# A change to a kernel

A Trainium2 kernel in Tile. Each change is traced through the code before it is run; then its result is given, and at the end why.

## The inputs

From the reference program:

~~~python
D_MODEL = 1024
BATCH = 1
SEQ = 512
DEPTH = 2
GRID_W = 64
CTX_LEN = 256
N_MIXERS = 2
N_ATTN_LAYERS = (DEPTH + 1) // 2
N_SSM_LAYERS = DEPTH // 2
EPS = 1e-6
HEAD_DIM = 64
N_HEADS = D_MODEL // HEAD_DIM
N_KV_HEADS = N_HEADS // 4
Q_PER_KV = N_HEADS // N_KV_HEADS
Q_DIM = N_HEADS * HEAD_DIM
QKV_DIM = (N_HEADS + 2 * N_KV_HEADS) * HEAD_DIM
WINDOW = 128
BLOCK = 128
ROPE_FREQS = HEAD_DIM // 4
ROPE_BASE = 10000.0
D_INNER = 2 * D_MODEL
SSM_HEAD_DIM = 64
SSM_HEADS = D_INNER // SSM_HEAD_DIM
SSM_GROUPS = 8
HEADS_PER_GROUP = SSM_HEADS // SSM_GROUPS
D_STATE = 128
D_CONV = 3
CHUNK = 128
CONV_DIM = D_INNER + 2 * SSM_GROUPS * D_STATE
IN_PROJ_DIM = D_INNER + CONV_DIM + 2 * SSM_HEADS
D_FF = ((8 * D_MODEL // 3 + 255) // 256) * 256
kernel_name = "hybrid_swa_ssd_diffusion_trunk"
F32 = jnp.float32
_drawn_inputs = setup_inputs
def setup_inputs(seed: int = 0) -> dict:
    key = jax.random.key(seed)
    ks = jax.random.split(key, 24)
    nrm = lambda k, shape, s: jax.random.normal(k, shape, F32) * s
    dt_init = jnp.exp(jax.random.uniform(ks[16], (N_SSM_LAYERS, 2, SSM_HEADS), F32,
                                         minval=math.log(1e-3), maxval=math.log(1e-1)))
    return {
        "x": nrm(ks[0], (BATCH, SEQ, D_MODEL), 1.0),
        "c": nrm(ks[1], (BATCH, D_MODEL), 1.0),
        "ctx": nrm(ks[2], (BATCH, CTX_LEN, D_MODEL), 1.0),
        "c_ctx": nrm(ks[3], (D_MODEL,), 1.0),
        "ada_w": nrm(ks[4], (DEPTH, D_MODEL, 6 * D_MODEL), 0.5 * D_MODEL ** -0.5),
        "ada_b": nrm(ks[5], (DEPTH, 6 * D_MODEL), 0.01),
        "norm_mix_g": 1.0 + nrm(ks[6], (DEPTH, D_MODEL), 0.05),
        "norm_ffn_g": 1.0 + nrm(ks[7], (DEPTH, D_MODEL), 0.05),
        "attn_w_qkv": nrm(ks[8], (N_ATTN_LAYERS, D_MODEL, QKV_DIM), D_MODEL ** -0.5),
        "attn_w_o": nrm(ks[9], (N_ATTN_LAYERS, Q_DIM, D_MODEL), Q_DIM ** -0.5),
        "attn_sinks": nrm(ks[10], (N_ATTN_LAYERS, N_HEADS), 1.0),
        "ssm_w_in": nrm(ks[11], (N_SSM_LAYERS, D_MODEL, IN_PROJ_DIM), D_MODEL ** -0.5),
        "ssm_conv_w": nrm(ks[12], (N_SSM_LAYERS, D_CONV, CONV_DIM), D_CONV ** -0.5),
        "ssm_conv_b": nrm(ks[13], (N_SSM_LAYERS, CONV_DIM), 0.01),
        "ssm_dt_bias": dt_init + jnp.log(-jnp.expm1(-dt_init)),
        "ssm_A_log": jnp.log(jax.random.uniform(ks[14], (N_SSM_LAYERS, 2, SSM_HEADS), F32, minval=1.0, maxval=16.0)),
        "ssm_D": 1.0 + nrm(ks[15], (N_SSM_LAYERS, SSM_HEADS), 0.1),
        "ssm_norm_g": 1.0 + nrm(ks[17], (N_SSM_LAYERS, D_INNER), 0.05),
        "ssm_w_out": nrm(ks[18], (N_SSM_LAYERS, D_INNER, D_MODEL), D_INNER ** -0.5),
        "ffn_w_gate": nrm(ks[19], (DEPTH, D_MODEL, D_FF), D_MODEL ** -0.5),
        "ffn_w_up": nrm(ks[20], (DEPTH, D_MODEL, D_FF), D_MODEL ** -0.5),
        "ffn_w_down": nrm(ks[21], (DEPTH, D_FF, D_MODEL), D_FF ** -0.5),
        "final_norm_g": 1.0 + nrm(ks[22], (D_MODEL,), 0.05),
    }
def setup_inputs(seed=0):
    import zlib
    import numpy as np
    out = dict(_drawn_inputs(seed))
    spreads = {}
    factors = {'ada_b': 3.406,
     'norm_mix_g': 2.797,
     'attn_sinks': 64.0,
     'ssm_conv_b': 8.0,
     'ssm_D': 44.944,
     'ssm_norm_g': 3.928}
    for name, (base, spread) in spreads.items():
        noise = np.random.default_rng([zlib.crc32(name.encode()), seed]).standard_normal(out[name].shape)
        drawn = base * np.exp(spread * noise) if base else spread * noise
        out[name] = __import__('jax').numpy.asarray(drawn.astype(out[name].dtype))
    for name, factor in factors.items():
        out[name] = (out[name] * factor).astype(out[name].dtype)
    return out
~~~

## The kernel

This version passes the check below. Parts that the changes do not touch are left out, as marked.

~~~python
from contextlib import ExitStack
import numpy as np
import concourse.bass as bass
import concourse.tile as tile
from concourse import mybir
from concourse._compat import with_exitstack
F32 = mybir.dt.float32
F32R = mybir.dt.float32r
AF = mybir.ActivationFunctionType
ALU = mybir.AluOpType
AX = mybir.AxisListType
PSUM = bass.MemoryType.PSUM
P = 128
D = 1024
KT = D // P
L = 512
NL = L // P
C = 256
NC_ = C // P
NT = NL + NC_
# ... lines 21 to 24 left out
DIN = 2048
G = 8
def shape_consts():
    p = np.arange(P)[:, None]
    f = np.arange(P)[None, :]
    ident = (p == f).astype(np.float32)
    tri = [(p <= f), (p >= f), (p > f), (p < f), (p >= 0) & (f >= 0)]
    ssm = np.concatenate([t.astype(np.float32) for t in tri] + [np.where(p <= f, 0.0, NEG), np.where(p >= f, 0.0, NEG)],
                         axis=1).astype(np.float32)
# ... lines 34 to 41 stand in the diff
    ang = np.stack([row, col], axis=-1)[:, :, None].astype(np.float32) * inv
# ... lines 43 to 49 stand in the diff
        self.nc, self.raw, self.pool = nc, raw, pool
        self.n = 0
    def load(self, ap):
        t = self.raw.tile([P, 1024], F32, tag="raw", name=f"raw{self.n}")
        self.n += 1
        s = ap.shape
        self.nc.sync.dma_start(out=t[:, : s[1] * s[2]].rearrange("p (a b) -> p a b", a=s[1]) if s[1] > 1 else t[:, : s[2]],
                               in_=ap if s[1] > 1 else ap[:, 0, :])
        return t
    def split(self, ap, gain=None):
        nc = self.nc
        t = self.load(ap)
        n = ap.shape[1] * ap.shape[2]
        hi = self.pool.tile([P, 1024], F32R, tag="whi", name=f"whi{self.n}")
        lo = self.pool.tile([P, 1024], F32R, tag="wlo", name=f"wlo{self.n}")
        if gain is None:
            nc.scalar.copy(out=hi[:, :n], in_=t[:, :n])
            nc.vector.tensor_tensor(out=lo[:, :n], in0=t[:, :n], in1=hi[:, :n].bitcast(F32), op=ALU.subtract)
        else:
            m = n // ap.shape[1]
            for i in range(ap.shape[1]):
                sl = slice(i * m, (i + 1) * m)
                g = gain[:, i:i + 1]
                nc.scalar.activation(out=hi[:, sl], in_=t[:, sl], func=AF.Copy, scale=g)
                nc.vector.scalar_tensor_tensor(out=lo[:, sl], in0=t[:, sl], scalar=g, in1=hi[:, sl].bitcast(F32),
                                               op0=ALU.mult, op1=ALU.subtract)
        return hi, lo
@with_exitstack
def kernel_body(ctx: ExitStack, tc: tile.TileContext, x, c, ctx_in, c_ctx, ada_w, ada_b,
                      norm_mix_g, norm_ffn_g, w_qkv, w_o, sinks, w_in, conv_w, conv_b, dt_bias,
                      A_log, ssm_D, ssm_norm_g, w_out, ffn_gate, ffn_up, ffn_down, final_g,
                      base_c, att_c, ssm_c, out, dbg=None):
    nc = tc.nc
    dbg = dbg or {}
    xs = [x[0, t * P:(t + 1) * P, :] for t in range(NL)] + [ctx_in[0, t * P:(t + 1) * P, :] for t in range(NC_)]
    cp = ctx.enter_context(tc.tile_pool(name="cp", bufs=1))
    raw = ctx.enter_context(tc.tile_pool(name="raw", bufs=4))
    small = ctx.enter_context(tc.tile_pool(name="small", bufs=4))
    dram = ctx.enter_context(tc.tile_pool(name="dram", bufs=1, space=bass.MemoryType.DRAM))
    def mm3(ps, ah, al, bh, bl, start, stop):
        nc.tensor.matmul(ps, lhsT=ah, rhs=bh, start=start, stop=False)
        nc.tensor.matmul(ps, lhsT=ah, rhs=bl, start=False, stop=False)
        nc.tensor.matmul(ps, lhsT=al, rhs=bh, start=False, stop=stop)
    ident = cp.tile([P, P], F32, name="ident")
# ... lines 94 to 96 left out
    negsink = cp.tile([P, 16], F32, name="negsink")
    sinkb = cp.tile([P, 16], F32, name="sinkb")
    cs = cp.tile([P, KT, 32], F32, name="cs")
    vecA = cp.tile([P, 64], F32, name="vecA")
    vecB = cp.tile([P, P], F32, name="vecB")
# ... lines 102 to 105 left out
    with tc.tile_pool(name="init", bufs=1) as ip, tc.tile_pool(name="initp", bufs=1, space=PSUM) as ipp:
# ... lines 107 to 119 left out
        tp = ipp.tile([P, 512], F32, name="tpA")
        nc.tensor.transpose(tp[:, 0:64], rowsA, ident[0:64, 0:64])
        nc.vector.tensor_copy(out=vecA, in_=tp[:, 0:64])
        nc.scalar.activation(out=cs[:, :, 0:2], in_=tp[:, 48:64].rearrange("p (v k) -> p k v", v=2), func=AF.Silu)
        tq = ipp.tile([P, 512], F32, name="tpB")
        nc.tensor.transpose(tq[:, 0:128], rowsB, ident)
        nc.tensor.transpose(tq[:, 128:256], rowsC, ident)
        nc.vector.tensor_copy(out=vecB, in_=tq[:, 0:128])
        nc.vector.tensor_copy(out=vecC, in_=tq[:, 128:256])
        nc.vector.tensor_scalar(out=negsink, in0=sinkb, scalar1=-1.0, scalar2=None, op0=ALU.mult)
    gmix = [vecA[:, 8 * i:8 * i + 8] for i in range(2)]
    gffn = [vecA[:, 16 + 8 * i:24 + 8 * i] for i in range(2)]
    gssm = vecA[:, 32:48]
    conv_bias = vecB[:, 96:128]
    conv_taps = [vecC[:, 32 * i:32 * i + 32] for i in range(3)]
# ... lines 135 to 172 stand in the diff
        nc.gpsimd.tensor_scalar(out=ss, in0=ss, scalar1=1.0 / n, scalar2=EPS, op0=ALU.mult, op1=ALU.add)
# ... lines 174 to 180 stand in the diff
        for hf in range(2):
            ps = pp.tile([P, 512], F32, tag="tr", name=f"ntr_{name}_{hf}")
            full = tmp.tile([P, 512], F32, tag="nfull", name=f"nfull_{name}_{hf}", bufs=bufs)
            for q in range(4):
                k = 4 * hf + q
# ... lines 186 to 193 stand in the diff
                                    op=ALU.subtract)
    es_w = ExitStack()
    wp = es_w.enter_context(tc.tile_pool(name="wA", bufs=8, reuse_waits="tile"))
    W.pool = wp
    es_o = ExitStack()
    hp = es_o.enter_context(tc.tile_pool(name="hA", bufs=NT, reuse_waits="tile"))
    es_a = ExitStack()
    atp = es_a.enter_context(tc.tile_pool(name="att", bufs=1, reuse_waits="tile"))
# ... lines 202 to 232 stand in the diff
            wh, wl = units[k // 2]
# ... lines 234 to 241 stand in the diff
        t2 = a2.tile([P, 512], F32, tag="rope2", name=f"rp2_{name}", bufs=1)
        nc.vector.tensor_tensor(out=t1[:, :n].rearrange("p (h f) -> p h f", h=nh), in0=ps[:, :n].rearrange("p (h f) -> p h f", h=nh),
                                in1=rope_c[:, t:t + 1, :].broadcast_to([P, nh, 64]), op=ALU.mult)
        v4 = lambda ap: ap.rearrange("p (h a s f) -> p h a s f", h=nh, a=2, s=2)
        sv = rope_s[:, t, :].rearrange("p (a s f) -> p a s f", a=2, s=2)
        for s in range(2):
            nc.vector.tensor_tensor(out=v4(t2[:, :n])[:, :, :, s, :], in0=v4(ps[:, :n])[:, :, :, 1 - s, :],
                                    in1=sv[:, :, s, :].unsqueeze(1).broadcast_to([P, nh, 2, 16]), op=ALU.mult)
        nc.gpsimd.tensor_tensor(out=t1[:, :n], in0=t1[:, :n], in1=t2[:, :n], op=ALU.add)
        return t1[:, :n]
    es_e.close()
    late = es_a.enter_context(tc.tile_pool(name="late", bufs=2, reuse_waits="tile"))
# ... lines 254 to 262 stand in the diff
        nc.scalar.copy(out=v[:, :, 0, :], in_=pv)
        nc.vector.tensor_tensor(out=v[:, :, 1, :], in0=pv, in1=v[:, :, 0, :].bitcast(F32), op=ALU.subtract)
        if t < NL:
            kf = rope(ps, t, 4, f"k{t}")
# ... lines 267 to 273 stand in the diff
        for i, dst in enumerate((kth, ktl)):
            tp = pt.tile([P, 512], F32R, tag="t", name=f"ktp_{t}_{i}")
# ... lines 276 to 287 stand in the diff
        for i in range(2):
            tp = pt.tile([P, 512], F32R, tag="t", name=f"qtp_{t}_{b}_{i}")
            for r in range(4):
                nc.tensor.transpose(tp[:, r * P:(r + 1) * P], q[:, 4 * i + r], identr)
# ... lines 292 to 380 stand in the diff
    gp = ctx.enter_context(tc.tile_pool(name="gate", bufs=1, side="right", reuse_waits="tile"))
    hc = es_h.enter_context(tc.tile_pool(name="hC", bufs=1, side="right", reuse_waits="tile"))
    es_b = ExitStack()
    tb = es_b.enter_context(tc.tile_pool(name="tB", bufs=2, reuse_waits="tile"))
    pB = es_b.enter_context(tc.tile_pool(name="pB", bufs=4, space=PSUM, reuse_waits="tile"))
    x_mid = dram.tile([NT, P, D], F32, name="x_mid")
    def h_tiles(name, ctx_too=True):
        r = [hr.tile([P, KT, L], F32R, tag="lat_hi", name=f"{name}_lh"), hr.tile([P, KT, L], F32R, tag="lat_lo", name=f"{name}_ll")]
        if ctx_too:
            r += [hc.tile([P, KT, C], F32R, tag="ctx_hi", name=f"{name}_ch"), hc.tile([P, KT, C], F32R, tag="ctx_lo", name=f"{name}_cl")]
# ... lines 391 to 403 left out
    def add_gated(xt, ps, gate, hf, tmp, name, bufs=2):
        sl = slice(hf * 512, hf * 512 + 512)
# ... lines 406 to 410 left out
    wo = [[W.split(w_o[0][kk * 256:(kk + 1) * 256, hf * 512:(hf + 1) * 512].rearrange("(k p) n -> p k n", p=P))
           for kk in range(4)] for hf in range(2)]
    tr_b = PP(pB, "tr")
    for t in range(NT):
        v = 0 if t < NL else 1
        xt = tb.tile([P, D], F32, tag="x1", name=f"x1_{t}")
        nc.scalar.dma_start(out=xt, in_=xs[t])
        for hf in range(2):
            ps = pB.tile([P, 512], F32, tag="g", name=f"wo_{t}_{hf}")
            for k in range(KT):
                wh, wl = wo[hf][k // 2]
                sl = slice((k % 2) * 512, (k % 2) * 512 + 512)
                mm3(ps, oh[t][:, k, :], ol[t][:, k, :], wh[:, sl], wl[:, sl], k == 0, k == KT - 1)
# ... lines 424 to 430 stand in the diff
    es_b.close()
    es_o.close()
    if dbg.get("stop") == "xa":
        es_h.close(); es_w.close()
        return
    def ffn(layer, h, xt, gate, es, sections, between):
        nt = len(xt)
        n = nt * P
        ap_ = es.enter_context(tc.tile_pool(name=f"act{layer}", bufs=5, reuse_waits="tile"))
        tf = es.enter_context(tc.tile_pool(name=f"tF{layer}", bufs=2, reuse_waits="tile"))
        pf = es.enter_context(tc.tile_pool(name=f"pF{layer}", bufs=1, space=PSUM, reuse_waits="tile"))
        def up_proj(m):
            cols = slice(m * P, (m + 1) * P)
            sg = tf.tile([P, n], F32, tag="sg", name=f"sg_{layer}_{m}", bufs=1)
            ah = ap_.tile([P, n], F32R, tag="ah", name=f"ah_{layer}_{m}")
            al = ap_.tile([P, n], F32R, tag="al", name=f"al_{layer}_{m}")
            pc = pf.tile([P, 512], F32, tag="c", name=f"pc_{layer}_{m}") if nt > NL else None
            for i, w in enumerate((ffn_gate, ffn_up)):
                wh, wl = W.split(w[layer][:, cols].rearrange("(k p) n -> p k n", p=P))
                wh, wl = wh.rearrange("p (k n) -> p k n", k=KT), wl.rearrange("p (k n) -> p k n", k=KT)
                pl_ = pf.tile([P, 512], F32, tag="gu", name=f"pl_{layer}_{m}_{i}", bufs=2)
                for k in range(KT):
                    mm3(pl_, wh[:, k, :], wl[:, k, :], h[0][:, k, :], h[1][:, k, :], k == 0, k == KT - 1)
                parts = [(pl_, slice(0, L))]
                if nt > NL:
                    pcs = pc[:, i * C:(i + 1) * C]
                    for k in range(KT):
                        mm3(pcs, wh[:, k, :], wl[:, k, :], h[2][:, k, :], h[3][:, k, :], k == 0, k == KT - 1)
                    parts.append((pcs, slice(L, L + C)))
                for ps, sl in parts:
                    if i == 0:
                        nc.scalar.activation(out=sg[:, sl], in_=ps, func=AF.Silu)
                    else:
                        nc.vector.tensor_tensor(out=sg[:, sl], in0=ps, in1=sg[:, sl], op=ALU.mult)
            nc.scalar.copy(out=ah, in_=sg)
            nc.gpsimd.tensor_tensor(out=al, in0=sg, in1=ah.bitcast(F32), op=ALU.subtract)
            return ah, al
        m0 = 0
# ... lines 469 to 475 stand in the diff
                    ps = pf.tile([P, 512], F32, tag="d", name=f"pd_{layer}_{si}_{t}_{hf}", bufs=2)
                    for i in range(size):
# ... lines 478 to 484 stand in the diff
    xt = []
    for t in range(NT):
# ... lines 487 to 505 stand in the diff
        for t in range(NT):
            nc.sync.dma_start(out=dbg["xb"][t], in_=xt[t])
    if dbg.get("stop") == "xb":
        es_f.close(); es_x.close(); es_w.close(); es_h.close()
        return
    hD = h_tiles("hD")
    for t in range(NT):
# ... lines 513 to 519 stand in the diff
    es_s = ExitStack()
    ws = es_s.enter_context(tc.tile_pool(name="wS", bufs=4, reuse_waits="tile"))
    W.pool = ws
    sc = es_s.enter_context(tc.tile_pool(name="sc", bufs=1, reuse_waits="tile"))
    pS = es_s.enter_context(tc.tile_pool(name="pS", bufs=2, space=PSUM, reuse_waits="tile"))
    y_mid = dram.tile([NL, P, DIN], F32, name="y_mid")
    scst = sc.tile([P, 7 * P], F32, name="scst")
    nc.scalar.dma_start(out=scst, in_=ssm_c)
    tri = [scst[:, i * P:(i + 1) * P] for i in range(5)]
    smask = [scst[:, (5 + i) * P:(6 + i) * P] for i in range(2)]
    row2 = sc.tile([P, 64], F32R, name="row2")
    nc.vector.tensor_tensor(out=row2, in0=ident[:, 0:64], in1=ident[:, 64:128], op=ALU.add)
# ... lines 532 to 545 left out
    with tc.tile_pool(name="dtp", bufs=1, reuse_waits="tile") as dp:
        wh, wl = W.split(w_in[0][:, 6144:6208].rearrange("(k p) n -> p k n", p=P))
# ... lines 548 to 553 left out
        tp = pS.tile([P, 512], F32, tag="t", name="dtT", bufs=1)
# ... lines 555 to 566 left out
        nc.vector.reciprocal(out=w, in_=w)
# ... lines 568 to 583 left out
        nc.scalar.copy(out=cum, in_=pcv)
# ... lines 585 to 605 left out
        nc.scalar.copy(out=cums[0:64, :], in_=ct[0:64, :])
        nc.vector.tensor_tensor(out=cums[64:128, :], in0=ct[0:64, :], in1=cums[0:64, :].bitcast(F32), op=ALU.subtract)
    sp = es_s.enter_context(tc.tile_pool(name="sp", bufs=2, reuse_waits="tile"))
    def fm_unit(c0):
        wh, wl = W.split(w_in[0][:, c0:c0 + P].rearrange("(k p) n -> p k n", p=P))
# ... lines 611 to 614 left out
        ps = pS.tile([P, 512], F32, tag="g", name=name)
# ... lines 616 to 627 left out
        r["xt"] = sp.tile([P, NL, 256], F32, tag="xt", name=f"xt_{g}", bufs=1)
# ... lines 629 to 633 left out
        r["C"] = sp.tile([P, L], F32, tag="C", name=f"C_{g}")
# ... lines 635 to 688 left out
        mh, ml = [], []
# ... lines 690 to 750 left out
            a = sp.tile([P, NL, P], F32R, tag="mh", name=f"mh_{g}_{h}", bufs=4)
# ... lines 752 to 763 left out
            nc.tensor.matmul(po, lhsT=r["C"][:, t * P:(t + 1) * P], rhs=H[:, t].rearrange("p d f -> p (d f)"), start=True, stop=True)
# ... lines 765 to 773 left out
            nc.gpsimd.tensor_tensor(out=xd, in0=r["xt"][:, t, :].rearrange("p (h f) -> p h f", h=4), in1=bc64(dskip[:, hd]), op=ALU.mult)
# ... lines 775 to 787 left out
        nxt = project(g + 1) if g + 1 < G else (None, [])
# ... lines 789 to 799 left out
    if dbg.get("stop") == "ym":
        with tc.tile_pool(name="dbgp", bufs=2) as q_:
# ... lines 802 to 807 left out
    xp = es_o.enter_context(tc.tile_pool(name="xres1", bufs=1, reuse_waits="tile"))
    es_w = ExitStack()
    wo_ = es_w.enter_context(tc.tile_pool(name="wO", bufs=8, reuse_waits="tile"))
    W.pool = wo_
    es_y = ExitStack()
    yp = es_y.enter_context(tc.tile_pool(name="yT", bufs=1, reuse_waits="tile"))
    ty = es_y.enter_context(tc.tile_pool(name="tY", bufs=2, reuse_waits="tile"))
    pO = es_y.enter_context(tc.tile_pool(name="pO", bufs=4, space=PSUM, reuse_waits="tile"))
    KO = DIN // P
    yh, yl = [], []
    for t in range(NL):
        a = yp.tile([P, KO, P], F32R, name=f"yh_{t}")
        b = yp.tile([P, KO, P], F32R, name=f"yl_{t}")
        for q in range(4):
# ... lines 822 to 824 left out
            tp = pO.tile([P, 512], F32, tag="tr", name=f"yT_{t}_{q}")
# ... lines 826 to 828 left out
            tv = tp.rearrange("p (k n) -> p k n", k=4)
# ... lines 830 to 834 left out
    xt = []
    for t in range(NL):
        xt.append(xp.tile([P, D], F32, name=f"xs_{t}"))
        nc.scalar.dma_start(out=xt[t], in_=x_mid[t])
    hF = h_tiles("hF", False)
    for hf in range(2):
        units = [W.split(w_out[0][kk * 256:(kk + 1) * 256, hf * 512:(hf + 1) * 512].rearrange("(k p) n -> p k n", p=P),
                         gain=gssm[:, 2 * kk:2 * kk + 2]) for kk in range(8)]
        for t in range(NL):
            ps = pO.tile([P, 512], F32, tag="g", name=f"so_{t}_{hf}")
            for k in range(KO):
                wh, wl = units[k // 2]
                sl = slice((k % 2) * 512, (k % 2) * 512 + 512)
                mm3(ps, yh[t][:, k, :], yl[t][:, k, :], wh[:, sl], wl[:, sl], k == 0, k == KO - 1)
# ... lines 849 to 862 stand in the diff
        nc.vector.scalar_tensor_tensor(out=o, in0=xt[t], scalar=rr, in1=fg, op0=ALU.mult, op1=ALU.mult)
        nc.sync.dma_start(out=out[0, t * P:(t + 1) * P, :], in_=o)
    es_f.close()
    es_w.close()
    es_o.close()
_INS = ['x', 'c', 'ctx', 'c_ctx', 'ada_w', 'ada_b', 'norm_mix_g', 'norm_ffn_g', 'attn_w_qkv', 'attn_w_o', 'attn_sinks',
        'ssm_w_in', 'ssm_conv_w', 'ssm_conv_b', 'ssm_dt_bias', 'ssm_A_log', 'ssm_D', 'ssm_norm_g', 'ssm_w_out',
        'ffn_w_gate', 'ffn_w_up', 'ffn_w_down', 'final_norm_g']
def kernel(**inputs):
# ... lines 872 to 875 left out
    named = [(n, np.ascontiguousarray(inputs[n])) for n in _INS]
    named += list(zip(("const_base", "const_att", "const_ssm"), shape_consts()))
    for name, a in named:
        arrays[f"in_{name}_dram"] = a
        args.append(nc.dram_tensor(f"in_{name}_dram", a.shape, mybir.dt.from_np(a.dtype), kind="ExternalInput").ap())
    args.append(nc.dram_tensor("out_0_dram", (1, L, D), F32, kind="ExternalOutput").ap())
# ... lines 882 to 885 left out
~~~

## The check

Each version is built for the chip and then run in the instruction-level simulator with its race detector on. The run must end, and the outputs must be finite and agree with the reference within bounds. A version can fail by a data race, a semaphore race, a deadlock, NaN or inf, wrong values, a read of memory that it has not written, or a refusal by the build. The simulator fills memory that was never written with NaN and refuses most reads of bytes that still belong to an earlier tile. Tile gives a tile its slot at its first write; tiles of one tag take their slots in the order in which the code first writes them, while other ready work may be reordered; a deadlock over slots is found when the kernel is built. The race detector takes semaphore waits and drains, with what follows from them, as order. Queue order serves between TensorE's matmuls and transposes, except in the row-tile case below; on another engine it does not order a compute instruction's write after an earlier compute instruction's read, whatever the distance. It also counts as data races, when nothing orders them, two engines on one PSUM bank and 32-partition quadrant, reads included; two matmuls from different row tiles of one tiling mode into one bank and quadrant; and two Pool instructions in which different Q7 cores both read or both write the same 16 partitions, the cores being counted from each operand's start partition. A wait on an engine's compute instruction covers its earlier compute instructions. Most reads of SBUF or PSUM bytes last written under another tensor's name are refused, padding included.

## Change 1, to the kernel above

~~~diff
--- before.py
+++ after.py
@@ -34,8 +34,7 @@
     zero = np.zeros((P, P), np.float32)
     prev = np.where(f >= p, 0.0, NEG).astype(np.float32)
     nxt = np.where(f <= p, 0.0, NEG).astype(np.float32)
-    mask_x = np.concatenate([zero, zero, prev, zero, nxt], axis=1)
-    mask_y = np.concatenate([zero, zero, zero, nxt], axis=1)
+    mask = np.concatenate([zero, zero, prev, zero, nxt, zero], axis=1)
     pos = np.arange(L, dtype=np.float32)
     row, col = np.floor(pos / 64).astype(np.float32), (pos % 64).astype(np.float32)
     inv = (np.float32(10000.0) ** (-np.arange(16, dtype=np.float32) / np.float32(16))).astype(np.float32)
@@ -43,7 +42,7 @@
     cos, sin = np.cos(ang).astype(np.float32), np.sin(ang).astype(np.float32)
     rc = np.stack([cos, cos], axis=2).reshape(NL, P, 64).transpose(1, 0, 2).reshape(P, NL * 64)
     rs = np.stack([-sin, sin], axis=2).reshape(NL, P, 64).transpose(1, 0, 2).reshape(P, NL * 64)
-    att = np.concatenate([mask_x, mask_y, rc, rs], axis=1)
+    att = np.concatenate([mask, rc, rs], axis=1)
     return ident, att, ssm
 class Weights:
     def __init__(self, nc, raw, pool):
@@ -135,38 +134,43 @@
     W = Weights(nc, raw, None)
     adat = ctx.enter_context(tc.tile_pool(name="adat", bufs=1))
     gates = {(i, j): dram.tile([2, D], F32, name=f"gate_{i}_{j}") for i in range(2) for j in (2, 5)}
-    def ada(layer, j, pp, gain=None):
-        ps = pp.tile([P, 512], F32, tag="ada", name=f"ada_{layer}_{j}")
-        for k in range(KT):
-            r = W.load(ada_w[layer, k * P:(k + 1) * P, j * D:(j + 1) * D].unsqueeze(1))
-            for ch in range(2):
-                g = 2 * (k % 2) + ch
-                nc.tensor.matmul(ps[32 * g:32 * g + 32, :], lhsT=cs[:, k, :], rhs=r[:, ch * 512:(ch + 1) * 512],
-                                 start=k < 2, stop=k >= KT - 2)
-        sb = adat.tile([P, 512], F32, tag="adasb", name=f"adasb_{layer}_{j}")
+    mod = {(i, j): cp.tile([P, 2, 8], F32, name=f"mod_{i}_{j}") for i in range(2) for j in range(6)}
+    mod_gain = {(i, 1): gmix[i] for i in range(2)} | {(i, 4): gffn[i] for i in range(2)}
+    def ada_chunk(layer, ja, jb, ch, pp):
+        nm = f"{layer}_{ja}_{ch}"
+        ps = pp.tile([P, 512], F32, tag="ada", name=f"ada_{nm}")
+        for u in range(KT // 2):
+            r = raw.tile([P, 1024], F32, tag="raw", name=f"raw_{nm}_{u}")
+            src = ada_w[layer, u * 256:(u + 1) * 256, :].rearrange("(k p) (j n) -> p k j n", p=P, j=6)
+            for i, j in enumerate((ja, jb)):
+                nc.sync.dma_start(out=r.rearrange("p (k j n) -> p k j n", k=2, j=2)[:, :, i, :], in_=src[:, :, j, ch * 256:(ch + 1) * 256])
+            for kk in range(2):
+                k = 2 * u + kk
+                g = k % 4
+                nc.tensor.matmul(ps[32 * g:32 * g + 32, :], lhsT=cs[:, k, :], rhs=r[:, kk * 512:(kk + 1) * 512],
+                                 start=k < 4, stop=k >= 4)
+        sb = adat.tile([P, 512], F32, tag="adasb", name=f"adasb_{nm}")
         nc.vector.tensor_copy(out=sb, in_=ps)
-        tp = pp.tile([P, 512], F32, tag="ada", name=f"adat_{layer}_{j}")
+        tp = pp.tile([P, 512], F32, tag="ada", name=f"adat_{nm}")
         for q in range(4):
             nc.tensor.transpose(tp[:, q * P:(q + 1) * P], sb[:, q * P:(q + 1) * P], ident)
-        tv = tp.rearrange("p (q g s) -> p g q s", q=4, g=4)[:, :, :, 0:2]
-        bias = vecB[:, 48 * layer + 8 * j:48 * layer + 8 * j + 8]
-        mt = cp.tile([P, 2, 8], F32, name=f"mod_{layer}_{j}")
-        m = mt.rearrange("p v k -> p k v")
-        for ch in range(2):
-            mh = m[:, 4 * ch:4 * ch + 4]
-            nc.vector.tensor_tensor(out=mh, in0=tv[:, 2 + ch],
-                                    in1=bias[:, 4 * ch:4 * ch + 4].unsqueeze(2).broadcast_to([P, 4, 2]), op=ALU.add)
-            nc.vector.tensor_tensor(out=mh, in0=tv[:, ch], in1=mh, op=ALU.add)
-        if gain is not None:
-            nc.vector.scalar_tensor_tensor(out=m, in0=m, scalar=1.0, in1=gain.unsqueeze(2).broadcast_to([P, 8, 2]),
-                                           op0=ALU.add, op1=ALU.mult)
-        if j in (2, 5):
-            tg = pp.tile([P, 512], F32, tag="ada", name=f"adag_{layer}_{j}")
-            nc.tensor.transpose(tg[0:16, 0:P], mt.rearrange("p v k -> p (v k)"), ident)
-            rows = adat.tile([16, P], F32, tag="adar", name=f"adar_{layer}_{j}")
-            nc.vector.tensor_copy(out=rows, in_=tg[0:16, 0:P])
-            nc.scalar.dma_start(out=gates[layer, j].rearrange("v (k p) -> (v k) p", p=P), in_=rows)
-        return m
+        part = small.tile([P, 4, 2], F32, tag="adap", name=f"adap_{nm}")
+        nc.vector.tensor_reduce(out=part, in_=tp.rearrange("p (q g s) -> p q s g", q=4, g=4)[:, :, 0:2, :], axis=AX.X, op=ALU.add)
+        for i, j in enumerate((ja, jb)):
+            m = mod[layer, j][:, :, 2 * ch:2 * ch + 2].rearrange("p v k -> p k v")
+            bias = vecB[:, 48 * layer + 8 * j + 2 * ch:48 * layer + 8 * j + 2 * ch + 2]
+            nc.vector.tensor_tensor(out=m, in0=part[:, 2 * i:2 * i + 2], in1=bias.unsqueeze(2).broadcast_to([P, 2, 2]), op=ALU.add)
+            gain = mod_gain.get((layer, j))
+            if gain is not None:
+                nc.vector.scalar_tensor_tensor(out=m, in0=m, scalar=1.0,
+                                               in1=gain[:, 2 * ch:2 * ch + 2].unsqueeze(2).broadcast_to([P, 2, 2]),
+                                               op0=ALU.add, op1=ALU.mult)
+            if j in (2, 5) and ch == 3:
+                tg = pp.tile([P, 512], F32, tag="ada", name=f"adag_{nm}_{j}")
+                nc.tensor.transpose(tg[0:16, 0:P], mod[layer, j].rearrange("p v k -> p (v k)"), ident)
+                rows = adat.tile([16, P], F32, tag="adar", name=f"adar_{nm}_{j}")
+                nc.vector.tensor_copy(out=rows, in_=tg[0:16, 0:P])
+                nc.scalar.dma_start(out=gates[layer, j].rearrange("v (k p) -> (v k) p", p=P), in_=rows)
     def rms(xt, junk, n, name):
         ss = small.tile([P, 1], F32, tag="ss", name=f"ss_{name}")
         nc.scalar.activation(out=junk, in_=xt, func=AF.Square, accum_out=ss)
@@ -174,7 +178,12 @@
         r = small.tile([P, 1], F32, tag="rstd", name=f"rstd_{name}")
         nc.gpsimd.tensor_tensor(out=r, in0=ss, in1=half, op=ALU.pow)
         return r
-    def norm_mod(xt, v, s, b, dh, dl, tmp, pp, name, bufs=2):
+    def affine(out_, in_, s, b, act):
+        if act:
+            nc.scalar.activation(out=out_, in_=in_, func=AF.Identity, scale=s, bias=b)
+        else:
+            nc.vector.tensor_scalar(out=out_, in0=in_, scalar1=s, scalar2=b, op0=ALU.mult, op1=ALU.add)
+    def norm_mod(xt, v, layer, j, dh, dl, tmp, pp, name, bufs=2):
         xn = tmp.tile([P, D], F32, tag="xn", name=f"xn_{name}", bufs=bufs)
         r = rms(xt, xn, D, name)
         nc.vector.tensor_scalar(out=xn, in0=xt, scalar1=r, scalar2=None, op0=ALU.mult)
@@ -186,8 +195,8 @@
                 nc.tensor.transpose(ps[:, q * P:(q + 1) * P], xn[:, k * P:(k + 1) * P], ident)
             for q in range(4):
                 k = 4 * hf + q
-                nc.vector.tensor_scalar(out=full[:, q * P:(q + 1) * P], in0=ps[:, q * P:(q + 1) * P],
-                                        scalar1=s[:, k, v:v + 1], scalar2=b[:, k, v:v + 1], op0=ALU.mult, op1=ALU.add)
+                affine(full[:, q * P:(q + 1) * P], ps[:, q * P:(q + 1) * P], mod[layer, j + 1][:, v, k:k + 1], mod[layer, j][:, v, k:k + 1],
+                       q % 2 == 1)
             fv = full.rearrange("p (k t) -> p k t", k=4)
             nc.scalar.copy(out=dh[:, 4 * hf:4 * hf + 4, :], in_=fv)
             nc.vector.tensor_tensor(out=dl[:, 4 * hf:4 * hf + 4, :], in0=fv, in1=dh[:, 4 * hf:4 * hf + 4, :].bitcast(F32),
@@ -202,31 +211,67 @@
     a2 = es_a.enter_context(tc.tile_pool(name="att2", bufs=2, reuse_waits="tile"))
     es_e = ExitStack()
     early = es_e.enter_context(tc.tile_pool(name="early", bufs=2, reuse_waits="tile"))
-    pg = es_a.enter_context(tc.tile_pool(name="pgA", bufs=2, space=PSUM, reuse_waits="tile"))
-    psS = es_a.enter_context(tc.tile_pool(name="psS", bufs=2, space=PSUM, reuse_waits="tile"))
     pt = es_a.enter_context(tc.tile_pool(name="ptA", bufs=2, space=PSUM, reuse_waits="tile"))
-    acst = atp.tile([P, 640 + 512 + 512], F32, name="acst")
-    mask_x, mask_y = acst[:, 0:640], acst[:, 640:1152]
-    rope_c = acst[:, 1152:1408].rearrange("p (t f) -> p t f", t=NL)
-    rope_s = acst[:, 1408:1664].rearrange("p (t f) -> p t f", t=NL)
+    es_k = ExitStack()
+    pk = es_k.enter_context(tc.tile_pool(name="pkA", bufs=1, space=PSUM, reuse_waits="tile"))
     class PP:
         def __init__(self, pool, tag):
             self.pool, self.tag = pool, tag
         def tile(self, shape, dt, tag=None, name=None):
             return self.pool.tile(shape, dt, tag=self.tag, name=name)
-    gemm_ps, tr_ps = PP(pg, "g"), PP(pt, "t")
-    s1 = ada(0, 1, gemm_ps, gmix[0])
-    b1 = ada(0, 0, gemm_ps)
-    nc.sync.dma_start(out=acst, in_=att_c)
-    hh, hl = [], []
-    order = [4, 5, 0, 1, 2, 3]
-    hh, hl = [None] * NT, [None] * NT
-    for t in order:
+    tr_ps = PP(pt, "t")
+    def col_unit(w, kk, c0):
+        return W.split(w[kk * 256:(kk + 1) * 256, c0:c0 + 512].rearrange("(k p) n -> p k n", p=P))
+    def col_units(w, c0):
+        return [col_unit(w, kk, c0) for kk in range(4)]
+    acst = atp.tile([P, 768 + 512], F32, name="acst")
+    mask = acst[:, 0:768].rearrange("p (a n) -> p a n", a=2)
+    rope_c = acst[:, 768:1024].rearrange("p (t f) -> p t f", t=NL)
+    rope_s = acst[:, 1024:1280].rearrange("p (t f) -> p t f", t=NL)
+    pairs = [(4, 5), (0, 1), (2, 3)]
+    xn, hh, hl, kvp = {}, {}, {}, {}
+    def load_x(t):
         xt = early.tile([P, D], F32, tag="xt", name=f"xt0_{t}")
-        nc.scalar.dma_start(out=xt, in_=xs[t])
+        nc.sync.dma_start(out=xt, in_=xs[t])
+        xn[t] = early.tile([P, D], F32, name=f"xn0_{t}", bufs=1)
+        r = rms(xt, xn[t], D, f"l0_{t}")
+        nc.vector.tensor_scalar(out=xn[t], in0=xt, scalar1=r, scalar2=None, op0=ALU.mult)
         hh[t] = hp.tile([P, KT, P], F32R, tag="hi", name=f"h0hi_{t}")
         hl[t] = hp.tile([P, KT, P], F32R, tag="lo", name=f"h0lo_{t}")
-        norm_mod(xt, 0 if t < NL else 1, s1, b1, hh[t], hl[t], early, tr_ps, f"l0_{t}")
+        kvp[t] = pk.tile([P, 512], F32, name=f"kvp_{t}")
+    kv = []
+    for ch in range(4):
+        ada_chunk(0, 0, 1, ch, tr_ps)
+        if ch == 0:
+            for p_ in pairs:
+                for t in p_:
+                    load_x(t)
+        kv.append(col_unit(w_qkv[0], ch, 1024))
+        if ch == 3:
+            nc.sync.dma_start(out=acst, in_=att_c)
+        for ta, tb_ in pairs:
+            v = 0 if ta < NL else 1
+            ps = pt.tile([P, 512], F32, tag="t", name=f"ntr0_{ch}_{ta}")
+            pv = ps.rearrange("p (a k n) -> p k a n", a=2, k=2)
+            full = early.tile([P, 2, 2, P], F32, tag="nfull", name=f"nfull0_{ch}_{ta}")
+            for i, t in enumerate((ta, tb_)):
+                for kk in range(2):
+                    k = 2 * ch + kk
+                    nc.tensor.transpose(pv[:, kk, i, :], xn[t][:, k * P:(k + 1) * P], ident)
+            for kk in range(2):
+                k = 2 * ch + kk
+                affine(full[:, :, kk, :], pv[:, kk], mod[0, 1][:, v, k:k + 1], mod[0, 0][:, v, k:k + 1], kk == 1)
+            for i, t in enumerate((ta, tb_)):
+                sl = slice(2 * ch, 2 * ch + 2)
+                nc.scalar.copy(out=hh[t][:, sl, :], in_=full[:, i])
+                nc.vector.tensor_tensor(out=hl[t][:, sl, :], in0=full[:, i], in1=hh[t][:, sl, :].bitcast(F32), op=ALU.subtract)
+        for p_ in pairs:
+            for t in p_:
+                for kk in range(2):
+                    k = 2 * ch + kk
+                    wh, wl = kv[ch]
+                    sl = slice(kk * 512, kk * 512 + 512)
+                    mm3(kvp[t], hh[t][:, k, :], hl[t][:, k, :], wh[:, sl], wl[:, sl], k == 0, k == KT - 1)
     def gemm_tok(t, units, name):
         ps = pg.tile([P, 512], F32, tag="g", name=name)
         for k in range(KT):
@@ -234,8 +279,6 @@
             sl = slice((k % 2) * 512, (k % 2) * 512 + 512)
             mm3(ps, hh[t][:, k, :], hl[t][:, k, :], wh[:, sl], wl[:, sl], k == 0, k == KT - 1)
         return ps
-    def col_units(w, c0):
-        return [W.split(w[kk * 256:(kk + 1) * 256, c0:c0 + 512].rearrange("(k p) n -> p k n", p=P)) for kk in range(4)]
     def rope(ps, t, nh, name):
         n = nh * 64
         t1 = a2.tile([P, 512], F32, tag="rope1", name=f"rp1_{name}", bufs=1)
@@ -254,9 +297,8 @@
     kth = atp.tile([P, 4, L + C], F32R, name="kth")
     ktl = atp.tile([P, 4, L + C], F32R, name="ktl")
     vhl = [None] * NT
-    kv = col_units(w_qkv[0], 1024)
-    for t in order:
-        ps = gemm_tok(t, kv, f"kv_{t}")
+    for t in (4, 5, 0, 1, 2, 3):
+        ps = kvp[t]
         v = atp.tile([P, 4, 2, 64], F32R, name=f"vhl_{t}")
         vhl[t] = v
         pv = ps[:, 256:512].rearrange("p (g d) -> p g d", g=4)
@@ -267,7 +309,7 @@
         else:
             kf = ps[:, 0:256]
         kf = kf.rearrange("p (g d) -> p g d", g=4).unsqueeze(2).broadcast_to([P, 4, 2, 64])
-        kk = a2.tile([P, 2, 4, 2, 64], F32R, tag="qhl", name=f"kk_{t}")
+        kk = a2.tile([P, 2, 4, 2, 64], F32R, tag="qhl", name=f"kk_{t}", bufs=1)
         nc.scalar.copy(out=kk[:, 0], in_=kf)
         nc.vector.tensor_tensor(out=kk[:, 1], in0=kf, in1=kk[:, 0].bitcast(F32), op=ALU.subtract)
         k0 = (t - NL) * P if t >= NL else C + t * P
@@ -276,12 +318,15 @@
             for g in range(4):
                 nc.tensor.transpose(tp[:, g * P:(g + 1) * P], kk[:, i, g], identr)
             nc.scalar.copy(out=dst[:, :, k0:k0 + P], in_=tp.rearrange("p (g k) -> p g k", g=4).bitcast(F32))
+    es_k.close()
+    pg = es_a.enter_context(tc.tile_pool(name="pgA", bufs=2, space=PSUM, reuse_waits="tile"))
+    psS = es_a.enter_context(tc.tile_pool(name="psS", bufs=2, space=PSUM, reuse_waits="tile"))
     qT = {}
     def q_tile(t, b, units):
         ps = gemm_tok(t, units, f"q_{t}_{b}")
         qf = rope(ps, t, 8, f"q{t}_{b}") if t < NL else ps[:, :]
         qf = qf.rearrange("p (h d) -> p h d", h=8)
-        q = a2.tile([P, 8, 2, 64], F32R, tag="qhl", name=f"qhl_{t}_{b}")
+        q = a2.tile([P, 8, 2, 64], F32R, tag="qhl", name=f"qhl_{t}_{b}", bufs=1)
         nc.scalar.copy(out=q[:, :, 0, :], in_=qf)
         nc.vector.tensor_tensor(out=q[:, :, 1, :], in0=qf, in1=q[:, :, 0, :].bitcast(F32), op=ALU.subtract)
         o = late.tile([P, 8, P], F32R, tag="qT", name=f"qT_{t}_{b}")
@@ -292,89 +337,96 @@
             nc.scalar.copy(out=o[:, 4 * i:4 * i + 4, :], in_=tp.rearrange("p (g k) -> p g k", g=4).bitcast(F32))
         qT[t, b] = o
     oh, ol = [None] * NT, [None] * NT
-    def attend(t, b):
-        q = qT.pop((t, b))
-        if b == 0:
+    pend = {}
+    def scores(t, b, gg):
+        q = qT[t, b]
+        g = 2 * b + gg
+        nm = f"{t}_{g}"
+        k_lo, k_hi = max(0, t - 1), min(NL - 1, t + 1)
+        keys = [NL, NL + 1] + (list(range(k_lo, k_hi + 1)) if t < NL else [])
+        n = len(keys) * P
+        pr = [late.tile([P, 2, 640], F32, tag="pr", name=f"pr_{nm}_{i}", bufs=4) for i in range(2)]
+        mx = small.tile([P, 4], F32, tag="mx", name=f"mx_{nm}")
+        den = small.tile([P, 4], F32, tag="den", name=f"den_{nm}")
+        for r in range(4):
+            S = psS.tile([P, 1024], F32, tag="S", name=f"S_{nm}_{r}")
+            pv = pr[r // 2][:, r % 2, :n]
+            for i, kk in enumerate((kth, ktl)):
+                nc.tensor.matmul(S[:, 256:512], lhsT=q[:, 4 * gg + r, :], rhs=kk[:, g, 0:C], start=i == 0, stop=i == 1)
+                if t < NL:
+                    nc.tensor.matmul(S[:, 512:512 + n - C], lhsT=q[:, 4 * gg + r, :],
+                                     rhs=kk[:, g, C + k_lo * P:C + (k_hi + 1) * P], start=i == 0, stop=i == 1)
+            sv = S[:, 256:256 + n]
+            if t < NL:
+                mk = acst[:, 0:n]
+                if t == 0:
+                    mk = mask[:, :, 0:256]
+                    sv, pv = sv.rearrange("p (a n) -> p a n", a=2), pv.rearrange("p (a n) -> p a n", a=2)
+                nc.vector.tensor_tensor_reduce(out=pv, in0=sv, in1=mk, scale=1.0, scalar=-3e38,
+                                               op0=ALU.add, op1=ALU.max, accum_out=mx[:, r:r + 1])
+            else:
+                nc.vector.tensor_reduce(out=mx[:, r:r + 1], in_=sv, axis=AX.X, op=ALU.max)
+                nc.scalar.copy(out=pv, in_=sv)
+        nm4 = small.tile([P, 4], F32, tag="nm4", name=f"nm4_{nm}")
+        ns = negsink[:, 4 * g:4 * g + 4]
+        nc.vector.scalar_tensor_tensor(out=nm4, in0=mx, scalar=-0.125, in1=ns, op0=ALU.mult, op1=ALU.min)
+        es = small.tile([P, 4], F32, tag="es", name=f"es_{nm}")
+        nc.gpsimd.tensor_tensor(out=es, in0=nm4, in1=sinkb[:, 4 * g:4 * g + 4], op=ALU.add)
+        nc.scalar.activation(out=es, in_=es, func=AF.Exp)
+        for r in range(4):
+            pv = pr[r // 2][:, r % 2, :n]
+            nc.scalar.activation(out=pv, in_=pv, func=AF.Exp, bias=nm4[:, r:r + 1], scale=0.125, accum_out=den[:, r:r + 1])
+        rin = small.tile([P, 4], F32, tag="rin", name=f"rin_{nm}")
+        nc.vector.tensor_tensor(out=den, in0=den, in1=es, op=ALU.add)
+        nc.vector.reciprocal(out=rin, in_=den)
+        for r in range(4):
+            pv = pr[r // 2][:, r % 2, :n]
+            nc.vector.tensor_scalar(out=pv, in0=pv, scalar1=rin[:, r:r + 1], scalar2=None, op0=ALU.mult)
+        pend[t, b, gg] = (keys, pr)
+    def values(t, b, gg):
+        keys, pr = pend.pop((t, b, gg))
+        g = 2 * b + gg
+        nm = f"{t}_{g}"
+        if g == 0:
             oh[t] = hp.tile([P, KT, P], F32R, tag="hi", name=f"ohi_{t}")
             ol[t] = hp.tile([P, KT, P], F32R, tag="lo", name=f"olo_{t}")
-        if t < NL:
-            k_lo, k_hi = max(0, t - 1), min(NL - 1, t + 1)
-            keys = [(NL, 0), (NL + 1, P)] + [(i, C + i * P) for i in range(k_lo, k_hi + 1)]
-        else:
-            keys = [(NL, 0), (NL + 1, P)]
-        n = len(keys) * P
-        for gg in range(2):
-            g = 2 * b + gg
-            nm = f"{t}_{g}"
-            pr = [late.tile([P, 2, 640], F32, tag="pr", name=f"pr_{nm}_{i}", bufs=3) for i in range(2)]
-            mx = small.tile([P, 4], F32, tag="mx", name=f"mx_{nm}")
-            den = small.tile([P, 4], F32, tag="den", name=f"den_{nm}")
-            srcs = []
+        po = pg.tile([P, 512], F32, tag="g", name=f"po_{nm}")
+        for ki, kt in enumerate(keys):
+            tp = pt.tile([P, 512], F32, tag="t", name=f"ptp_{nm}_{ki}")
             for r in range(4):
-                S = psS.tile([P, 1024], F32, tag="S", name=f"S_{nm}_{r}")
-                for i, kk in enumerate((kth, ktl)):
-                    nc.tensor.matmul(S[:, 256:512], lhsT=q[:, 4 * gg + r, :], rhs=kk[:, g, 0:C], start=i == 0, stop=i == 1)
-                    if t < NL:
-                        nc.tensor.matmul(S[:, 512:512 + n - C], lhsT=q[:, 4 * gg + r, :],
-                                         rhs=kk[:, g, C + k_lo * P:C + (k_hi + 1) * P], start=i == 0, stop=i == 1)
-                sv = S[:, 256:256 + n]
-                if t < NL:
-                    mask = mask_y if t == 0 else mask_x[:, :n]
-                    nc.vector.tensor_tensor_reduce(out=pr[r // 2][:, r % 2, :n], in0=sv, in1=mask, scale=1.0, scalar=-3e38,
-                                                   op0=ALU.add, op1=ALU.max, accum_out=mx[:, r:r + 1])
-                else:
-                    nc.vector.tensor_reduce(out=mx[:, r:r + 1], in_=sv, axis=AX.X, op=ALU.max)
-                    nc.scalar.copy(out=pr[r // 2][:, r % 2, :n], in_=sv)
-            nm4 = small.tile([P, 4], F32, tag="nm4", name=f"nm4_{nm}")
-            ns = negsink[:, 4 * g:4 * g + 4]
-            nc.vector.scalar_tensor_tensor(out=nm4, in0=mx, scalar=-0.125, in1=ns, op0=ALU.mult, op1=ALU.min)
-            es = small.tile([P, 4], F32, tag="es", name=f"es_{nm}")
-            nc.gpsimd.tensor_tensor(out=es, in0=nm4, in1=sinkb[:, 4 * g:4 * g + 4], op=ALU.add)
-            nc.scalar.activation(out=es, in_=es, func=AF.Exp)
-            for r in range(4):
-                nc.scalar.activation(out=pr[r // 2][:, r % 2, :n], in_=pr[r // 2][:, r % 2, :n], func=AF.Exp, bias=nm4[:, r:r + 1], scale=0.125,
-                                     accum_out=den[:, r:r + 1])
-            rin = small.tile([P, 4], F32, tag="rin", name=f"rin_{nm}")
-            nc.vector.tensor_tensor(out=den, in0=den, in1=es, op=ALU.add)
-            nc.vector.reciprocal(out=rin, in_=den)
-            for r in range(4):
-                nc.vector.tensor_scalar(out=pr[r // 2][:, r % 2, :n], in0=pr[r // 2][:, r % 2, :n], scalar1=rin[:, r:r + 1], scalar2=None, op0=ALU.mult)
-            po = pg.tile([P, 512], F32, tag="g", name=f"po_{nm}")
-            for ki, (kt, _) in enumerate(keys):
-                tp = pt.tile([P, 512], F32, tag="t", name=f"ptp_{nm}_{ki}")
-                for r in range(4):
-                    nc.tensor.transpose(tp[:, r * P:(r + 1) * P], pr[r // 2][:, r % 2, ki * P:(ki + 1) * P], ident)
-                ph = late.tile([P, 512], F32R, tag="ph", name=f"ph_{nm}_{ki}")
-                pl = late.tile([P, 512], F32R, tag="pl", name=f"pl_{nm}_{ki}")
-                nc.scalar.copy(out=ph, in_=tp)
-                nc.vector.tensor_tensor(out=pl, in0=tp, in1=ph.bitcast(F32), op=ALU.subtract)
-                vv = vhl[kt][:, g].rearrange("p s d -> p (s d)")
-                nc.tensor.matmul(po, lhsT=vv, rhs=ph, start=ki == 0, stop=False)
-                nc.tensor.matmul(po, lhsT=vv, rhs=pl, start=False, stop=ki == len(keys) - 1)
-            pov = po.rearrange("p (a e q) -> p a e q", a=2, e=2)
-            of = late.tile([P, 2, P], F32, tag="of", name=f"of_{nm}", bufs=1)
-            nc.scalar.copy(out=of[0:64], in_=pov[64:128, :, 0, :])
-            nc.scalar.copy(out=of[64:128], in_=pov[0:64, :, 1, :])
-            nc.vector.tensor_tensor(out=of[0:64], in0=pov[0:64, :, 0, :], in1=of[0:64], op=ALU.add)
-            nc.vector.tensor_tensor(out=of[64:128], in0=pov[64:128, :, 1, :], in1=of[64:128], op=ALU.add)
-            nc.scalar.copy(out=oh[t][:, 2 * g:2 * g + 2, :], in_=of)
-            nc.gpsimd.tensor_tensor(out=ol[t][:, 2 * g:2 * g + 2, :], in0=of, in1=oh[t][:, 2 * g:2 * g + 2, :].bitcast(F32),
-                                    op=ALU.subtract)
-    qw0 = col_units(w_qkv[0], 0)
-    torder = [0, 1, 2, 3, 4, 5]
-    q_tile(0, 0, qw0)
-    for i, t in enumerate(torder):
-        if i + 1 < NT:
-            q_tile(torder[i + 1], 0, qw0)
-        if i == 0:
-            qw1 = col_units(w_qkv[0], 512)
-            ada(0, 2, gemm_ps)
-            s2 = ada(0, 4, gemm_ps, gffn[0])
-            b2 = ada(0, 3, gemm_ps)
-            ada(0, 5, gemm_ps)
-        q_tile(t, 1, qw1)
-        attend(t, 0)
-        attend(t, 1)
+                nc.tensor.transpose(tp[:, r * P:(r + 1) * P], pr[r // 2][:, r % 2, ki * P:(ki + 1) * P], ident)
+            ph = late.tile([P, 512], F32R, tag="ph", name=f"ph_{nm}_{ki}")
+            pl = late.tile([P, 512], F32R, tag="pl", name=f"pl_{nm}_{ki}")
+            nc.scalar.copy(out=ph, in_=tp)
+            nc.vector.tensor_tensor(out=pl, in0=tp, in1=ph.bitcast(F32), op=ALU.subtract)
+            vv = vhl[kt][:, g].rearrange("p s d -> p (s d)")
+            nc.tensor.matmul(po, lhsT=vv, rhs=ph, start=ki == 0, stop=False)
+            nc.tensor.matmul(po, lhsT=vv, rhs=pl, start=False, stop=ki == len(keys) - 1)
+        pov = po.rearrange("p (a e q) -> p a e q", a=2, e=2)
+        of = late.tile([P, 2, P], F32, tag="of", name=f"of_{nm}", bufs=1)
+        nc.scalar.copy(out=of[0:64], in_=pov[64:128, :, 0, :])
+        nc.scalar.copy(out=of[64:128], in_=pov[0:64, :, 1, :])
+        nc.vector.tensor_tensor(out=of[0:64], in0=pov[0:64, :, 0, :], in1=of[0:64], op=ALU.add)
+        nc.vector.tensor_tensor(out=of[64:128], in0=pov[64:128, :, 1, :], in1=of[64:128], op=ALU.add)
+        nc.scalar.copy(out=oh[t][:, 2 * g:2 * g + 2, :], in_=of)
+        nc.gpsimd.tensor_tensor(out=ol[t][:, 2 * g:2 * g + 2, :], in0=of, in1=oh[t][:, 2 * g:2 * g + 2, :].bitcast(F32),
+                                op=ALU.subtract)
+    qw = [col_units(w_qkv[0], 0), col_units(w_qkv[0], 512)]
+    work = [(t, b) for t in (4, 5, 0, 1, 2, 3) for b in range(2)]
+    seq = [(t, b, gg) for t, b in work for gg in range(2)]
+    chunks = [(0, 3, 4, ch) for ch in range(4)] + [(0, 2, 5, ch) for ch in range(4)]
+    q_tile(*work[0], qw[0])
+    q_tile(*work[1], qw[1])
+    scores(*seq[0])
+    for i in range(len(seq)):
+        if i + 1 < len(seq):
+            scores(*seq[i + 1])
+        values(*seq[i])
+        if i % 2 == 1 and i // 2 + 2 < len(work):
+            t, b = work[i // 2 + 2]
+            q_tile(t, b, qw[b])
+        if i % 2 == 1 and i >= 5 and chunks:
+            ada_chunk(*chunks.pop(0), tr_ps)
     es_a.close()
     es_h = ExitStack()
     hr = ctx.enter_context(tc.tile_pool(name="hR", bufs=1, side="right", reuse_waits="tile"))
@@ -424,7 +476,7 @@
             add_gated(xt, ps, G1[v], hf, tb, f"o_{t}_{hf}")
         nc.scalar.dma_start(out=x_mid[t], in_=xt)
         dh, dl = h_slice(h2, t)
-        norm_mod(xt, v, s2, b2, dh, dl, tb, tr_b, f"l0f_{t}", bufs=1)
+        norm_mod(xt, v, 0, 3, dh, dl, tb, tr_b, f"l0f_{t}", bufs=1)
     if "xa" in dbg:
         for t in range(NT):
             nc.sync.dma_start(out=dbg["xa"][t], in_=x_mid[t])
@@ -469,7 +521,10 @@
         for si, size in enumerate(sections):
             ms = range(m0, m0 + size)
             m0 += size
-            acts = [up_proj(m) for m in ms]
+            acts = []
+            for m in ms:
+                acts.append(up_proj(m))
+                between(m, pf)
             wd = [W.split(ffn_down[layer][m * P:(m + 1) * P, :].unsqueeze(1)) for m in ms]
             for t in range(nt):
                 for hf in range(2):
@@ -478,7 +533,6 @@
                         mm3(ps, acts[i][0][:, t * P:(t + 1) * P], acts[i][1][:, t * P:(t + 1) * P],
                             wd[i][0][:, hf * 512:(hf + 1) * 512], wd[i][1][:, hf * 512:(hf + 1) * 512], i == 0, i == size - 1)
                     add_gated(xt[t], ps, gate[0 if t < NL else 1], hf, tf, f"d_{layer}_{si}_{t}_{hf}")
-            between(si, pf)
         return tf, pf
     es_x = ExitStack()
     xp = es_x.enter_context(tc.tile_pool(name="xres", bufs=1, reuse_waits="tile"))
@@ -487,19 +541,10 @@
         xt.append(xp.tile([P, D], F32, name=f"xr_{t}"))
         nc.scalar.dma_start(out=xt[t], in_=x_mid[t])
     G2 = load_gate(0, 5, 2)
-    mods = {}
-    def ada_between(si, pp):
-        if si == 0:
-            mods["s1"] = ada(1, 1, pp, gmix[1])
-        elif si == 1:
-            mods["b1"] = ada(1, 0, pp)
-        elif si == 2:
-            ada(1, 2, pp)
-        elif si == 3:
-            mods["s2"] = ada(1, 4, pp, gffn[1])
-        elif si == 4:
-            mods["b2"] = ada(1, 3, pp)
-            ada(1, 5, pp)
+    chunks = [(1, 0, 1, ch) for ch in range(4)] + [(1, 2, 5, ch) for ch in range(4)] + [(1, 3, 4, ch) for ch in range(4)]
+    def ada_between(m, pp):
+        if (m % 2 == 0 or m == 3) and chunks:
+            ada_chunk(*chunks.pop(0), pp)
     es_f = ExitStack()
     tf, pf = ffn(0, h2, xt, G2, es_f, [4, 4, 4, 4, 4, 2], ada_between)
     if "xb" in dbg:
@@ -513,7 +558,7 @@
         if t < NL:
             nc.scalar.dma_start(out=x_mid[t], in_=xt[t])
         dh, dl = h_slice(hD, t)
-        norm_mod(xt[t], 0 if t < NL else 1, mods["s1"], mods["b1"], dh, dl, tf, PP(pf, "tr"), f"l1_{t}", bufs=1)
+        norm_mod(xt[t], 0 if t < NL else 1, 1, 0, dh, dl, tf, PP(pf, "tr"), f"l1_{t}", bufs=1)
     es_f.close()
     es_x.close()
     es_w.close()
@@ -849,14 +894,14 @@
             add_gated(xt[t], ps, G1[0], hf, ty, f"so_{t}_{hf}", bufs=1)
             if hf == 1:
                 dh, dl = h_slice(hF, t)
-                norm_mod(xt[t], 0, mods["s2"], mods["b2"], dh, dl, ty, PP(pO, "tr"), f"l1f_{t}", bufs=1)
+                norm_mod(xt[t], 0, 1, 3, dh, dl, ty, PP(pO, "tr"), f"l1f_{t}", bufs=1)
     es_y.close()
     G2 = load_gate(1, 5, 1)
     es_f = ExitStack()
     xp = es_f.enter_context(tc.tile_pool(name="fgp", bufs=1, reuse_waits="tile"))
     fg = xp.tile([P, D], F32, name="fg")
     nc.scalar.dma_start(out=fg, in_=final_g.partition_broadcast(P))
-    tf, pf = ffn(1, hF, xt, G2, es_f, [4, 4, 4, 4, 4, 2], lambda si, pp: None)
+    tf, pf = ffn(1, hF, xt, G2, es_f, [4, 4, 4, 4, 4, 2], lambda m, pp: None)
     for t in range(NL):
         o = tf.tile([P, D], F32, tag="xn", name=f"out_{t}", bufs=2)
         rr = rms(xt[t], o, D, f"fin_{t}")
~~~

### Trace

1. Hunks in order.
 - `shape_consts`: one 768-column mask replaces 640 + 512; `att` is 1280 columns.
 - `ada` becomes `ada_chunk`: tags "raw", "ada", "adasb", "adap", "adar"; `mod` tiles live in `cp`.
 - `affine` alternates ScalarE and VectorE reads of a transpose bank; `norm_mod` takes `layer, j`.
 - Early phase: PSUM pool `pk` (6 `kvp` banks), six `xn0` tiles, chunked norm and KV accumulation.
 - "qhl" gets one buffer; `pk` closes before `pg` and `psS` open.
 - `attend` splits into `scores` and `values`, "pr" gets four buffers, and the work order changes.
 - FFN: `between` runs per `m` with 12 chunks; callers read `mod`.

2. Mask. The blocks are zero, zero, prev, zero, nxt, zero. For t=1, n = 5·128 = 640 and `acst[:, 0:n]` gives zero, zero, prev, zero, nxt, matching context, context, 0, 1, 2. For t=3, n = 512 gives zero, zero, prev, zero for keys 2 and 3. For t=0, the view with a=2 has 384 columns per half. `mask[:, :, 0:256]` takes columns 0:256 and 384:640, that is zero, zero, zero, nxt. Operands are all [P,2,256], and `accum_out` stays [P,1]. Constants fill 768+256+256 = 1280 columns, exactly the size of `acst`; the rope views at 768:1024 and 1024:1280 agree.

3. `ada_chunk` data. For u=0, `src` is p, k=2, j=6, n=1024; each DMA moves [P,2,256] into `[:, :, i, :]`. Thus `r[:, kk*512:(kk+1)*512]` holds 256 columns of ja, then 256 of jb, for k=2u+kk. Both halves are written before the matmul reads 512 columns. Do the starts damage each other? k=0..3 start in quadrants 0..3, k=4..7 add and stop there. The Trainium skill on PSUM says a start clears only the bank in the quadrants written, so four groups in one bank are independent. They differ in column tile, not row tile: `cs[:, k, :]` spans 128 partitions. All 128 rows are written before the copy to `sb`.

4. The transposed layout is q·128 + 32g + s. The reduce view `p q s g`, limited to s 0:2, is [P,4,2,4] and sums g into `part` [P,4,2]. q 0 and 1 belong to ja, 2 and 3 to jb, matching `part[:, 2 * i:2 * i + 2]`. At ch=3, i=1, j=5, layer=1 the bias columns are 48+40+6 = 94 to 95, inside the 96 before `conv_bias`. Gains cover j=1 and 4 with two columns per chunk. Each VectorE operation has one PSUM input at most. The gate transpose at ch==3 reads all eight k, of which chunks 0 to 2 wrote six earlier and this chunk two.

5. Are all modulations written before use? Layer 0 j 0/1: chunk ch writes k=2ch, 2ch+1, and the same trip's `affine` calls read exactly those. Layer 0 j 3/4 and 2/5: odd i ≥ 5 gives 5,7,...,23, ten chances for eight chunks; the last runs at i=19, before `es_a.close()`. Layer 1: m even in 0..20 gives 11, plus m=3 gives 12, equal to the chunk count; the last is at m=20 of 22. `norm_mod(..., 0, 3)`, `(1, 0)` and `(1, 3)` read scale from j+1 and shift from j, as the removed pairs did.

6. Early norm. Pair (4,5), ch=0: `pv[:, kk, i, :]` addresses a·256 + k·128; four transposes fill 512 columns. The two `affine` calls write both kk of `full`, and `full[:, i]` is [P,2,128], equal to `hh[t][:, 0:2, :]`. For the last trip, ch=3, the slice is 6:8. `v` is 1 only for pair (4,5), so no pair mixes streams. `xn[t]` is written by Square, then by the scaling, before its transposes.

7. Could ScalarE and VectorE collide on the transpose bank? `affine` puts kk=0 on VectorE and kk=1 on ScalarE, with disjoint columns in one bank. The PSUM page counts read against read as a collision, so this needs an order. Both go through one PSUM tile, and Tile's bank tracker serialises any same-bank pair of two engines within a tensor. The alternating q in `norm_mod` closes the same way. Identity with [P,1] scale and bias is a form ACTIVATE accepts.

8. KV accumulation. Each `kvp_t` has its own 2 KiB bank; `k == 0` starts once, in ch=0, and k=7 stops in ch=3. Interleaved "t" matmuls use other banks, so no foreign start clears the bits. All eight k are accumulated before `ps = kvp[t]`.

9. PSUM count: pt 2 + pk 6 = 8. After `es_k.close()`: pt 2 + pg 2 + psS 2·2 = 8. FFN: c 1, gu 2, d 2, ada 1, tr 1 = 7. In FFN the "ada" tag has one slot: `ps` is copied to `sb` before `tp` is first written, and `tg` follows the reduce. No cycle.

10. SBUF. `early`: xt 8192 + xn 24576 + nfull 4096 = 36864 bytes. `late`: qT 8192 + pr 20480 + ph/pl 8192 + of 1024 = 37888, previously 32768. Offsetting it, qhl loses 4096 and `acst` 1536, while "adap" adds about 4·32 = 128. The late-phase sum changes by 5120 − 5632 + 128 = −384 bytes, and `early` stays below `late`. The total does not grow.

11. Could the reordered attention deadlock on slots? qT has two slots: (4,0) and (4,1) fill them. `q_tile(5,0)` at i=1 follows `scores` for seq 0, 1 and 2, so all readers of (4,0) stand earlier. At i=3, (4,1) is finished the same way; the last q_tile, work[11], comes at i=19. "pr": `scores(seq[1])` takes slots 3 and 4, `values(seq[0])` frees two, and only then does seq 2 need them. "hi"/"lo": `oh[4]` is first written in values(0), after both q_tiles of t=4 released `hh[4]`. `oh[5]` at i=4 follows q_tile(5,1) at i=3. One-buffer "qhl" is consumed by its own transposes before the next write.

12. Weights: kv takes four of eight slots, `qw` the other four, then four freed by finished kv matmuls. On the sync queue, `load_x` has two xt slots, and each release needs only `rms` and the scaling of that tile, which need no later sync DMA. The last pair closes likewise.

13. Weighing: no unwritten read, missing chunk, space growth or slot cycle came out. The riskiest new access is the split `affine` read of one PSUM bank, closed by Tile's same-tensor bank ordering. A smaller risk is the three-dimensional accumulating reduce at t=0, whose shapes agree. The forecast is a pass.

Verdict before the run: it passes the check (chance of passing: 86 in 100).

### Result

The version passed the check.

## Why change 1 passed

A near version read memory that it had not written, or went out of bounds:

~~~text
RuntimeError: Attempt to read data for sbuf tensor mod_1_4_127 (id: 28) accessed memory that's uninitialized
~~~

From that version to this one:

~~~diff
--- before.py
+++ after.py
@@ -544,5 +544,5 @@
     chunks = [(1, 0, 1, ch) for ch in range(4)] + [(1, 2, 5, ch) for ch in range(4)] + [(1, 3, 4, ch) for ch in range(4)]
     def ada_between(m, pp):
-        if m % 2 == 0 and chunks:
+        if (m % 2 == 0 or m == 3) and chunks:
             ada_chunk(*chunks.pop(0), pp)
     es_f = ExitStack()
~~~

The easiest place to break is the count of deferred modulation chunks. Layer 1 queues twelve chunks, with `(1, 3, 4, 3)` last, and each call of `ada_between` pops at most one. `sections` sums to 22, so `m` runs 0 to 21. The test `m % 2 == 0` alone holds for 0, 2, ..., 20, eleven times, and `chunks` would still hold the last entry. The added `or m == 3` makes twelve, the last at `m` = 20.

The near version lacked only that term. Its `mod[1, 4]` and `mod[1, 3]` never got the columns of `2 * ch:2 * ch + 2` for `ch` = 3, which are k = 6 and 7. The later `norm_mod(xt[t], 0, 1, 3, ...)` takes its scale from `mod[layer, j + 1]`. The message names `mod_1_4` as uninitialized, which fits. The first refused operand is likely the scale at k = 6; the message gives no instruction.

Nothing else would have caught the shortage: `and chunks` only guards against popping an empty list, and the layer 1 FFN passes a lambda that does nothing. The deciding rule is the checker's, shown by the message: bytes read must have been written. The counts come from the code.

On a chip. No chip run of this version is shown, and a pass in the simulator leaves that open.

The trace in hindsight. The forecast was right. Step 5 decided it: it counted eleven even values of `m` plus `m=3` against twelve chunks, and ten chances against eight for layer 0. Both recount correctly. One sentence is too wide: step 10's "The total does not grow" holds for the attention phase it summed, but `small` stays open for the whole kernel, so the later phases gain the bytes of "adap" with nothing to offset them. Step 13 ranked the split `affine` read as the riskiest access, while the near version's failure was the count that step 5 had already closed. The pass settles the open doubts on the simulator's side: the slot order of step 11, the accumulating reduce at t=0, and step 9's six `kvp` banks, which rested on these six untagged tiles, each with its own name, getting separate slots, a builder behaviour it did not quote. Step 10 added raw bytes without padding, and the build found room.

To carry over. When a block computed whole is split into chunks popped from a list inside another loop, count the trips on which the pop's condition holds against the list's length, and find the last chunk's first reader; a guard such as `and chunks` hides a surplus of trips but does nothing about a shortage.
